# A change to a kernel

A Trainium2 kernel in Tile. Each change is traced through the code before it is run; then its result is given, and at the end why.

## The inputs

From the reference program:

~~~python
D_MODEL = 2048
BATCH = 1
SEQ = 256
DEPTH = 1
DEC_BATCH = 8
DEC_SEQ = 4
PAST_LEN = 2048
PAGE_SIZE = 128
D_MIX = 2 * D_MODEL
D_SSD = D_MIX // 2
SSD_HEAD_DIM = 64
SSD_HEADS = D_SSD // SSD_HEAD_DIM
SSD_GROUPS = 4
SSD_STATE = 128
SSD_CHUNK = 128
CONV_W = 4
CONV_DIM = D_SSD + 2 * SSD_GROUPS * SSD_STATE
D_CM = D_MIX - D_SSD
CM_GROUPS = 16
CM_GROUP_DIM = D_CM // CM_GROUPS
CM_CHUNK = 128
D_FF = -(-(8 * D_MODEL) // (3 * 256)) * 256
D_PLE = 256
D_IN = 2 * D_SSD + 2 * SSD_GROUPS * SSD_STATE + SSD_HEADS + 2 * D_CM
EPS = 1e-6
kernel_name = "hybrid_ssd_chunkmlp_decoder_step"
_first_inputs = setup_inputs
~~~

The reference program's inputs, by name, type and shape:

~~~text
x_prompt: float32 [1, 256, 2048]
x_sample: float32 [8, 4, 2048]
state_ssm: float32 [1, 8, 32, 64, 128]
state_conv: float32 [1, 8, 3, 3072]
p_prompt: float32 [1, 1, 256, 256]
p_sample: float32 [1, 8, 4, 256]
g_mix: float32 [1, 2048]
w_in: float32 [1, 2048, 9248]
conv_w: float32 [1, 4, 3072]
conv_b: float32 [1, 3072]
dt_bias: float32 [1, 32]
a_log: float32 [1, 32]
d_skip: float32 [1, 32]
g_ssd: float32 [1, 2048]
g_cm: float32 [1, 2048]
w_s: float32 [1, 16, 128, 128]
b_s: float32 [1, 16, 128]
w_out: float32 [1, 4096, 2048]
g_ffn: float32 [1, 2048]
w_gate: float32 [1, 2048, 5632]
w_up: float32 [1, 2048, 5632]
w_down: float32 [1, 5632, 2048]
g_pg: float32 [1, 2048]
w_pg: float32 [1, 2048, 2048]
w_ple: float32 [1, 256, 2048]
g_final: float32 [2048]
~~~

## The kernel

This version passes the check below. Parts that the changes do not touch are left out, as marked.

~~~python
import math
from contextlib import ExitStack
import numpy as np
import concourse.bass as bass
import concourse.tile as tile
from concourse import mybir
from concourse._compat import with_exitstack
F32 = mybir.dt.float32
F32R = mybir.dt.float32r
I32 = mybir.dt.int32
AF = mybir.ActivationFunctionType
ALU = mybir.AluOpType
PSUM = bass.MemoryType.PSUM
P = 128
# ... lines 15 to 21 stand in the diff
NVEC = 232
C_T1, C_U, C_I, C_I4, C_RM, C_TS, C_US, C_BM = 0, 128, 256, 384, 416, 424, 552, 680
NCST = 936
@with_exitstack
def hybrid_step(ctx: ExitStack, tc: tile.TileContext, xT, wa, wd, wple, pT, vec, cst, wdt, dtal,
                sconv, h0T, wsT, wsS, bsP, bsS,
                o_y, o_ssmp, o_conv, o_ssms, o_v):
    nc = tc.nc
# ... lines 30 to 39 stand in the diff
        return cp.tile(shape, dt, tag=name, name=name, bufs=bufs)
    def r3(ap, b):
        return ap.rearrange("p (a b) -> p a b", b=b)
    def bc_in(ap, n):
        return ap.unsqueeze(2).to_broadcast([ap.shape[0], ap.shape[1], n])
    def bc_mid(ap, n):
        return ap.unsqueeze(1).to_broadcast([ap.shape[0], n, ap.shape[1]])
    def f32(ap):
        return ap.bitcast(F32)
    def rsqrt_compact(ss, n, eps, name):
        x = small([P, 3], name + "x")
        y = small([P, 3], name + "y")
        t = small([P, 3], name + "t")
        nc.vector.tensor_scalar(x, ss, 1.0 / n, eps, op0=ALU.mult, op1=ALU.add)
        nc.vector.tensor_scalar(t.bitcast(I32), x.bitcast(I32), 1, None, op0=ALU.logical_shift_right)
        nc.vector.tensor_scalar(y.bitcast(I32), t.bitcast(I32), -1, 0x5F3759DF, op0=ALU.mult, op1=ALU.add)
        for _ in range(3):
            nc.vector.tensor_mul(t, y, y)
            nc.vector.scalar_tensor_tensor(t, t, -0.5, x, op0=ALU.mult, op1=ALU.mult)
# ... lines 59 to 80 stand in the diff
    class SumSq:
# ... lines 82 to 95 stand in the diff
        elif const is not None:
            nc.scalar.activation(hi, x, AF.Copy, scale=const)
            nc.vector.scalar_tensor_tensor(lo, x, const, f32(hi), op0=ALU.mult, op1=ALU.subtract)
        else:
            nc.scalar.copy(hi, x)
            nc.vector.tensor_sub(lo, x, f32(hi))
        return hi, lo
    def load(src, k):
        raw = st.tile([P, 2048], F32, tag="raw", name="raw")
        nc.sync.dma_start(raw[:, :k * P], src.rearrange("p k m -> p (k m)"))
        return raw
    def split_w(raw, k0, n):
        w_hi = st.tile([P, 1024], F32R, tag="whi", name="whi")
        w_lo = st.tile([P, 1024], F32R, tag="wlo", name="wlo")
        a, b = w_hi[:, :n * P], w_lo[:, :n * P]
        r = raw[:, k0 * P:(k0 + n) * P]
        nc.scalar.copy(a, r)
        nc.vector.tensor_sub(b, r, f32(a))
        return w_hi, w_lo
    def mm3(ps, w, k, act, first, last):
        hi, lo = act
        wh, wl = w[0][:, k * P:(k + 1) * P], w[1][:, k * P:(k + 1) * P]
# ... lines 118 to 129 stand in the diff
                for i in range(n):
                    mm3(ps, w, i, acts[at], at == 0, at == total - 1)
                    at += 1
        return ps
    vecs = small([P, NVEC], "vec")
    csts = small([P, NCST], "cst")
    dtals = small([P, 64], "dtal")
    scv = small([P, 24, 8, 3], "scv")
    cvo = small([P, 24, 9, 3], "cvo")
    ones = small([P, P], "ones")
    T1, U, ident = (csts[:, c:c + P] for c in (C_T1, C_U, C_I))
    I4 = csts[:, C_I4:C_I4 + 32]
    rmask = csts[:, C_RM:C_RM + 8]
    TsR, UsR = csts[0:32, C_TS:C_TS + P], csts[0:32, C_US:C_US + P]
    Ts, Us = TsR[:, 0:32], UsR[:, 0:32]
# ... lines 145 to 196 stand in the diff
        nc.vector.reciprocal(w, w)
        nc.vector.tensor_mul(w, w, t)
        nc.vector.tensor_mul(s, w, w)
        nc.vector.tensor_scalar_mul(t, s, 1.0 / 17.0)
        for j in (15, 13, 11, 9, 7, 5, 3):
            nc.vector.scalar_tensor_tensor(t, t, 1.0 / j, s, op0=ALU.add, op1=ALU.mult)
        nc.vector.scalar_tensor_tensor(t, t, 1.0, w, op0=ALU.add, op1=ALU.mult)
        nc.vector.tensor_scalar_max(x, x, 0.0)
        nc.vector.scalar_tensor_tensor(dt, t, 2.0, x, op0=ALU.mult, op1=ALU.add)
# ... lines 206 to 211 stand in the diff
        nc.tensor.matmul(ps[:, 64:96], lhsT=UsR, rhs=dtA[0:32, 2], start=True, stop=True)
# ... lines 213 to 226 stand in the diff
        cb = st.tile([P, 315], F32, tag="cbuf", name="cbuf", bufs=2)
        pr, sa = cb[:, 0:259], cb[:, 259:315].rearrange("p (b t) -> p b t", t=7)
        nc.gpsimd.memset(pr[:, 0:3], 0.0)
        nc.gpsimd.tensor_copy(sa[:, :, 0:3], scv[:, i])
        nc.vector.tensor_mul(pr[:, 3:259], ps[:, 0:256], rs[:, 0:256])
        nc.vector.tensor_mul(sa[:, :, 3:7], r3(ps[:, 256:288], 4), r3(rs[:, 256:288], 4))
        nc.gpsimd.tensor_copy(cvo[:, i, 0], pr[:, 256:259])
        nc.gpsimd.tensor_copy(cvo[:, i, 1:9], sa[:, :, 4:7])
# ... lines 235 to 242 stand in the diff
            nc.vector.scalar_tensor_tensor(asm, sa[:, :, j:j + 4], wt[j], asm, op0=ALU.mult, op1=ALU.add)
        nc.scalar.activation(t, a, AF.Tanh)
        nc.vector.scalar_tensor_tensor(a, t, 1.0, a, op0=ALU.add, op1=ALU.mult)
        conv[i] = a
    def ssd_group(g):
        sd = sd_box["pool"]
# ... lines 249 to 382 stand in the diff
        nc.vector.tensor_mul(zr, ps, rs_box["rs"])
        nc.scalar.activation(t, zr, AF.Tanh, scale=0.5)
        nc.vector.scalar_tensor_tensor(zr, t, 1.0, zr, op0=ALU.add, op1=ALU.mult)
# ... lines 386 to 401 stand in the diff
        nc.scalar.activation(t, t, AF.Tanh, scale=GELU_B)
# ... lines 403 to 409 stand in the diff
        v, t = gelu2(ps)
        nv.add(v, scratch=t)
# ... lines 412 to 466 stand in the diff
    def advance(n=1):
        for _ in range(n):
            while side:
                try:
                    next(side[0])
# ... lines 472 to 522 stand in the diff
        ps = mtile([wa[88 + m]], ycat[16:])
# ... lines 524 to 529 stand in the diff
    for half in range(2):
        hid = []
# ... lines 532 to 586 stand in the diff
    c[:, C_T1:C_T1 + P] = i[:, None] <= i[None, :]
    c[:, C_U:C_U + P] = i[:, None] > i[None, :]
    c[:, C_I:C_I + P] = i[:, None] == i[None, :]
    tok = i % 32
    c[:, C_I4:C_I4 + 32] = tok[:, None] == np.arange(32)[None, :]
    c[:, C_RM:C_RM + 8] = (tok // 4)[:, None] == np.arange(8)[None, :]
    a = np.arange(32)
    same = (a[:, None] // 4) == (tok[None, :] // 4)
    c[0:32, C_TS:C_TS + P] = same & (a[:, None] <= tok[None, :])
    c[0:32, C_US:C_US + P] = same & (a[:, None] > tok[None, :])
    c[:, C_BM:C_BM + 256] = ((a[None, :] // 4) == np.arange(8)[:, None]).reshape(1, 256)
    return c
def _tiles(w):
    k, m = w.shape
    return w.reshape(k // P, P, m // P, P).transpose(2, 1, 0, 3)
def _cols(v):
    return v.reshape(-1, P).T
def _layout(a):
    f = {k: np.asarray(v) for k, v in a.items()}
    x = np.concatenate([f["x_prompt"].reshape(256, 2048), f["x_sample"].reshape(32, 2048)])
    p = np.concatenate([f["p_prompt"].reshape(256, 256), f["p_sample"].reshape(32, 256)])
    w_in = f["w_in"][0]
    wi = _tiles(np.concatenate([w_in[:, :5120], w_in[:, 5152:]], axis=1))
# ... lines 610 to 616 stand in the diff
    wple = _tiles(f["w_ple"][0]).reshape(2, 8, P, 2, P).transpose(0, 2, 1, 3, 4).reshape(2, P, 2048)
    cw = f["conv_w"][0].reshape(4, 24, P).transpose(2, 1, 0).reshape(P, 96)
    vec = np.concatenate([_cols(f["g_mix"][0]), _cols(f["g_ffn"][0]), _cols(f["g_pg"][0]), _cols(f["g_final"]),
                          _cols(f["g_ssd"][0]), _cols(f["g_cm"][0]), _cols(np.repeat(f["d_skip"][0], 64)),
                          _cols(f["conv_b"][0]), cw], axis=1)
    dtal = np.broadcast_to(np.concatenate([f["dt_bias"][0], f["a_log"][0]]), (P, 64))
    h0 = f["state_ssm"][0].transpose(3, 0, 1, 2).reshape(P, 2, 4, 4, 512).transpose(3, 1, 0, 2, 4)
    ws = f["w_s"][0]
    bs = f["b_s"][0]
    out = dict(
        xT=x.T.reshape(16, P, NT).transpose(1, 0, 2), wa=wa, wd=wd, wple=wple,
        pT=p.T.reshape(2, P, NT).transpose(1, 0, 2), vec=vec, cst=_consts(),
        wdt=w_in[:, 5120:5152].reshape(16, P, 32).transpose(1, 0, 2), dtal=dtal,
        sconv=f["state_conv"][0].reshape(8, 3, 24, P).transpose(3, 2, 0, 1), h0T=h0,
        wsT=ws.transpose(2, 0, 1), wsS=np.broadcast_to(ws[:, :4, :4], (P, 16, 4, 4)),
        bsP=bs.reshape(1, 2048), bsS=np.broadcast_to(bs[:, :4], (P, 16, 4)),
    )
    return {k: np.ascontiguousarray(v) for k, v in out.items()}
_INS = ["xT", "wa", "wd", "wple", "pT", "vec", "cst", "wdt", "dtal", "sconv", "h0T", "wsT", "wsS", "bsP", "bsS"]
_OUTS = [((P, 16, NT), "float32"), ((P, 2048), "float32"), ((P, 24, 9, 3), "float32"),
         ((4, 2, P, 4, 512), "float32"), ((P, 16, 32), "float32")]
def kernel(**inputs):
# ... lines 639 to 643 left out
    for name in _INS:
        a = lay[name]
        arrays[f"in_{name}_dram"] = a
        args.append(nc.dram_tensor(f"in_{name}_dram", a.shape, mybir.dt.from_np(a.dtype), kind="ExternalInput").ap())
    for i, (shape, dtype) in enumerate(_OUTS):
        dt = mybir.dt.from_np(np.dtype(dtype))
        args.append(nc.dram_tensor(f"out_{i}_dram", shape, dt, kind="ExternalOutput").ap())
# ... lines 651 to 659 left out
    return tuple(np.ascontiguousarray(t) for t in (
        y[:256].reshape(1, 256, 2048), y[256:].reshape(8, 4, 2048), ssm_p, cv[0:1][None], ssm_s, cv[1:][None], vs))
~~~

## The check

Each version is built for the chip and then run in the instruction-level simulator with its race detector on. The run must end, and the outputs must be finite and agree with the reference within bounds. A version can fail by a data race, a semaphore race, a deadlock, NaN or inf, wrong values, a read of memory that it has not written, or a refusal by the build. The simulator fills memory that was never written with NaN and refuses most reads of bytes that still belong to an earlier tile. Tile gives a tile its slot at its first write; tiles of one tag take their slots in the order in which the code first writes them, while other ready work may be reordered; a deadlock over slots is found when the kernel is built. The race detector takes semaphore waits and drains, with what follows from them, as order. Queue order serves between TensorE's matmuls and transposes, except in the row-tile case below; on another engine it does not order a compute instruction's write after an earlier compute instruction's read, whatever the distance. It also counts as data races, when nothing orders them, two engines on one PSUM bank and 32-partition quadrant, reads included; two matmuls from different row tiles of one tiling mode into one bank and quadrant; and two Pool instructions in which different Q7 cores both read or both write the same 16 partitions, the cores being counted from each operand's start partition. A wait on an engine's compute instruction covers its earlier compute instructions. Most reads of SBUF or PSUM bytes last written under another tensor's name are refused, padding included.

## Change 1, to the kernel above

~~~diff
--- before.py
+++ after.py
@@ -15,7 +15,7 @@
 NT = 288
 KD = 16
 EPS = 1e-6
-NSLAB = 80
+NSLAB = 72
 GELU_A = math.sqrt(0.044715)
 GELU_B = math.sqrt(2.0 / math.pi)
 V_MIX, V_FFN, V_PG, V_FIN, V_SSD, V_CM, V_DSK, V_CB, V_CW = 0, 16, 32, 48, 64, 80, 96, 112, 136
@@ -30,10 +30,13 @@
     cp = ctx.enter_context(tc.tile_pool(name="const", bufs=1))
     st = ctx.enter_context(tc.tile_pool(name="stream", bufs=3))
     sp = ctx.enter_context(tc.tile_pool(name="slabs", bufs=NSLAB))
+    box = dict(pool=sp, tag="slab", bufs=NSLAB)
     pa = ctx.enter_context(tc.tile_pool(name="pacc", bufs=3, space=PSUM))
     pb = ctx.enter_context(tc.tile_pool(name="pbig", bufs=5, space=PSUM))
     def slab(dt=F32, name="slab"):
         return sp.tile([P, NT], dt, tag="slab", name=name)
+    def tmp(name):
+        return box["pool"].tile([P, NT], F32, tag=box["tag"], name=name, bufs=box["bufs"])
     def big(name="pb"):
         return pb.tile([P, 512], F32, tag="pb", name=name)
     def small(shape, name, bufs=1, dt=F32):
@@ -59,22 +62,26 @@
             nc.vector.scalar_tensor_tensor(y, t, 1.5, y, op0=ALU.add, op1=ALU.mult)
         return y
     def rep4(pool, ap, eng=None):
-        r = pool.tile([P, P], F32, tag="rep4", name="rep4", bufs=2)
+        r = pool.tile([P, P], F32, tag="rep4", name="rep4", bufs=2 if pool is cp else 5)
         (eng or nc.gpsimd).tensor_copy(r3(r, 32), bc_mid(ap, 4))
         return r
     def rstd_compact(acc, n, eps, name):
+        accs = acc if isinstance(acc, list) else [acc]
         ps = big()
         for c in range(3):
-            lhs = acc[:, c * P:(c + 1) * P] if c < 2 else rep4(cp, acc[:, 256:288], nc.vector)
-            nc.tensor.matmul(ps[:, c:c + 1], lhsT=lhs, rhs=ones[:, 0:1], start=True, stop=True)
+            for i, a in enumerate(accs):
+                lhs = a[:, c * P:(c + 1) * P] if c < 2 else rep4(cp, a[:, 256:288], nc.vector)
+                nc.tensor.matmul(ps[:, c:c + 1], lhsT=lhs, rhs=ones[:, 0:1], start=i == 0, stop=i == len(accs) - 1)
         return rsqrt_compact(ps[:, 0:3], n, eps, name)
-    def bcast_tokens(r):
+    def bcast_tokens(r, keep_psum=False):
         ps = big()
         for c in range(2):
             nc.tensor.matmul(ps[:, c * P:(c + 1) * P], lhsT=r[:, c:c + 1].to_broadcast([P, P]),
                              rhs=ident, start=True, stop=True)
         nc.tensor.matmul(ps[:, 256:288], lhsT=r[0:32, 2:3].to_broadcast([32, P]),
                          rhs=ident[0:32, 0:32], start=True, stop=True)
+        if keep_psum:
+            return ps[:, :NT]
         o = slab(name="rs")
         nc.scalar.copy(o, ps[:, :NT])
         return o
@@ -82,14 +89,15 @@
         def __init__(self):
             self.acc = None
         def add(self, x, scratch=None):
-            s = slab(name="sq") if scratch is None else scratch
+            s = scratch if scratch is not None else tmp("sq") if self.acc is not None else slab(name="sq")
             nc.scalar.activation(s, x, AF.Square)
             if self.acc is None:
                 self.acc = s
             else:
                 nc.gpsimd.tensor_add(self.acc, self.acc, s)
-    def split(x, gain=None, const=None):
-        hi, lo = slab(F32R, "hi"), slab(F32R, "lo")
+    def split(x, gain=None, const=None, make=None):
+        make = make or slab
+        hi, lo = make(F32R, "hi"), make(F32R, "lo")
         if gain is not None:
             nc.scalar.activation(hi, x, AF.Identity, scale=gain)
             nc.vector.scalar_tensor_tensor(lo, x, gain, f32(hi), op0=ALU.mult, op1=ALU.subtract)
@@ -118,12 +126,12 @@
         nc.tensor.matmul(ps, lhsT=wh, rhs=hi, start=first, stop=False)
         nc.tensor.matmul(ps, lhsT=wh, rhs=lo, start=False, stop=False)
         nc.tensor.matmul(ps, lhsT=wl, rhs=hi, start=False, stop=last)
-    def mtile(srcs, acts):
+    def mtile(srcs, acts, loaded=None):
         ps = pa.tile([P, NT], F32, tag="acc", name="acc")
         total, at = len(acts), 0
         for src in srcs:
             k = src.shape[1]
-            raw = load(src, k)
+            raw = loaded.pop(0) if loaded else load(src, k)
             for k0 in range(0, k, 8) if k > 11 else ((0, 6) if k > 8 else (0,)):
                 n = min(8, k - k0) if k > 11 else ((6, k - 6)[k0 > 0] if k > 8 else k)
                 w = split_w(raw, k0, n)
@@ -145,52 +153,82 @@
     bmask = csts[:, C_BM:C_BM + 256]
     def vcol(base, i):
         return vecs[:, base + i:base + i + 1]
+    warm = small([P, 1], "warm")
+    nc.gpsimd.memset(ones, 1.0)
+    nc.scalar.activation(warm, ones[:, 0:1], AF.Exp)
     start = tc.tile_pool(name="start", bufs=1)
     s0 = start.__enter__()
     xin = [s0.tile([P, 4, NT], F32, name=f"xin{q}") for q in range(4)]
     wdts = s0.tile([P, KD, 32], F32, name="wdts")
-    nc.sync.dma_start(vecs, vec)
-    nc.sync.dma_start(xin[0], xT[:, 0:4])
-    for q in range(1, 4):
-        nc.gpsimd.dma_start(xin[q], xT[:, 4 * q:4 * q + 4])
-    nc.gpsimd.dma_start(wdts, wdt)
-    nc.gpsimd.dma_start(csts, cst)
-    nc.gpsimd.dma_start(dtals, dtal)
-    nc.gpsimd.dma_start(scv, sconv)
-    nc.gpsimd.memset(ones, 1.0)
+    gw = s0.tile([P, KD, 32], F32, name="gw")
     cwh = small([P, 120], "cwh")
+    wu = big("warm")
+    for _ in range(14):
+        nc.tensor.matmul(wu[:, 0:P], lhsT=ones, rhs=ones, start=True, stop=True)
+    nc.scalar.dma_start(vecs, vec)
+    first = []
+    for q in range(4):
+        nc.sync.dma_start(xin[q], xT[:, 4 * q:4 * q + 4])
+        raw = st.tile([P, 2048], F32, tag="raw", name="raw")
+        nc.sync.dma_start(raw[:, 0:1024].rearrange("p (m k) -> p m k", m=2),
+                          wa[0:2, :, 4 * q:4 * q + 4].rearrange("m p k j -> p m (k j)"))
+        first.append(raw)
+        if q == 0:
+            nc.sync.dma_start(wdts, wdt)
+    w2 = load(wa[2], KD)
+    nc.sync.dma_start(csts, cst)
+    nc.sync.dma_start(dtals, dtal)
+    nc.sync.dma_start(scv, sconv)
+    xk = [xin[k // 4][:, k % 4] for k in range(KD)]
+    n_act = []
+    ps01 = [pa.tile([P, NT], F32, tag="acc", name="acc") for _ in range(2)]
+    pdt = big("pdt")
+    for q in range(4):
+        n_act += [split(xk[k], gain=vcol(V_MIX, k)) for k in range(4 * q, 4 * q + 4)]
+        w = split_w(first[q], 0, 8)
+        for m in range(2):
+            for k in range(4):
+                mm3(ps01[m], w, 4 * m + k, n_act[4 * q + k], q == 0 and k == 0, q == 3 and k == 3)
+        if q == 0:
+            nc.vector.tensor_mul(gw, wdts, bc_in(vecs[:, V_MIX:V_MIX + 16], 32))
+        for k in range(4):
+            nc.tensor.matmul(pdt[32 * k:32 * k + 32, 0:NT], lhsT=gw[:, 4 * q + k], rhs=xk[4 * q + k],
+                             start=q == 0, stop=q == 3, tile_position=(0, 32 * k))
     nc.vector.tensor_scalar_mul(cwh, vecs[:, V_CB:V_CB + 120], 0.5)
-    xk = [xin[k // 4][:, k % 4] for k in range(KD)]
-    nrm = SumSq()
-    n_act = []
-    for k in range(KD):
-        n_act.append(split(xk[k], gain=vcol(V_MIX, k)))
-        nrm.add(xk[k])
-    gw = s0.tile([P, KD, 32], F32, name="gw")
-    nc.gpsimd.tensor_mul(gw, wdts, bc_in(vecs[:, V_MIX:V_MIX + 16], 32))
-    xrep = s0.tile([P, KD, P], F32, name="xrep")
-    for q in range(4):
-        for r_ in range(4):
-            nc.gpsimd.tensor_copy(xrep[:, 4 * q:4 * q + 4, 32 * r_:32 * r_ + 32], xin[q][:, :, 256:288])
+    def x_sumsq():
+        sq = [s0.tile([P, 4, NT], F32, name=f"sq{q}") for q in range(4)]
+        for q in range(4):
+            nc.scalar.activation(sq[q], xin[q], AF.Square)
+            if q % 2:
+                nc.vector.tensor_add(sq[q - 1], sq[q - 1], sq[q])
+        a = sq[0]
+        nc.vector.tensor_add(a, a, sq[2])
+        nc.vector.tensor_add(a[:, 0:2], a[:, 0:2], a[:, 2:4])
+        nc.vector.tensor_add(a[:, 0], a[:, 0], a[:, 1])
+        return a[:, 0]
     dt = small([P, 3, 32], "dt")
     dtA = small([P, 3, 32], "dtA")
+    dtAh = small([P, 3, 32], "dtAh", dt=F32R)
+    dtAl = small([P, 3, 32], "dtAl", dt=F32R)
+    Ur = small([P, P], "Ur", dt=F32R)
     dec = small([P, 3, 32], "dec")
     Etm = small([P, 2, 32], "Etm")
     dec1 = small([P, 32], "dec1")
     decS = small([P, 8, 32], "decS")
     rs_box = {}
+    def norm_work():
+        rs_box["r"] = rstd_compact(x_sumsq(), 2048.0, EPS, "rm")
     def dt_work():
-        r = rstd_compact(nrm.acc, 2048.0, EPS, "rm")
-        rs_box["rs"] = bcast_tokens(r)
+        df = s0.tile([P, 384], F32, name="dtf")
+        nc.scalar.copy(df[:, 0:NT], pdt[:, 0:NT])
+        nc.vector.tensor_copy(r3(df[:, NT:384], 32), bc_mid(df[:, 256:288], 3))
         pd = big("pd")
         for c in range(3):
-            for k in range(KD):
-                lhs = xk[k][:, c * P:(c + 1) * P] if c < 2 else xrep[:, k]
-                nc.tensor.matmul(pd[:, 32 * c:32 * c + 32], lhsT=lhs, rhs=gw[:, k], start=k == 0, stop=k == KD - 1)
+            nc.tensor.matmul(pd[:, 32 * c:32 * c + 32], lhsT=df[:, c * P:(c + 1) * P], rhs=I4, start=True, stop=True)
         x, t, w, s = (small([P, 3, 32], "dtw" + n) for n in "xtws")
         for c in range(3):
-            nc.vector.scalar_tensor_tensor(x[:, c], pd[:, 32 * c:32 * c + 32], r[:, c:c + 1], dtals[:, 0:32],
-                                           op0=ALU.mult, op1=ALU.add)
+            nc.vector.scalar_tensor_tensor(x[:, c], pd[:, 32 * c:32 * c + 32], rs_box["r"][:, c:c + 1],
+                                           dtals[:, 0:32], op0=ALU.mult, op1=ALU.add)
         nc.vector.scalar_tensor_tensor(t, x, -1.0, x, op0=ALU.mult, op1=ALU.max)
         nc.scalar.activation(t, t, AF.Exp, scale=-1.0)
         nc.vector.tensor_scalar_add(w, t, 2.0)
@@ -206,6 +244,9 @@
         ea = small([P, 32], "ea")
         nc.scalar.activation(ea, dtals[:, 32:64], AF.Exp)
         nc.vector.scalar_tensor_tensor(dtA, dt, -1.0, bc_mid(ea, 3), op0=ALU.mult, op1=ALU.mult)
+        nc.vector.tensor_copy(dtAh, dtA)
+        nc.vector.tensor_sub(dtAl, dtA, f32(dtAh))
+        nc.scalar.copy(Ur, U)
     def decay_work():
         ps = big("pdec")
         nc.tensor.matmul(ps[:, 0:64], lhsT=U, rhs=dtA[:, 0:2], start=True, stop=True)
@@ -213,14 +254,17 @@
         nc.tensor.matmul(ps[:, 96:128], lhsT=T1, rhs=dtA[:, 1], start=True, stop=True)
         nc.tensor.matmul(ps[:, 128:160], lhsT=TsR, rhs=dtA[0:32, 2], start=True, stop=True)
         nc.tensor.matmul(ps[:, 160:192], lhsT=ones, rhs=dtA[:, 1], start=True, stop=True)
+        nc.scalar.activation(dec.rearrange("p a b -> p (a b)"), ps[:, 0:96], AF.Exp)
+        nc.scalar.activation(Etm.rearrange("p a b -> p (a b)"), ps[:, 96:160], AF.Exp)
+        nc.scalar.activation(dec1, ps[:, 160:192], AF.Exp)
+    def decay_sample():
+        ps = big("pdec")
         for b in range(8):
             nc.tensor.matmul(ps[:, 192 + 32 * b:224 + 32 * b], lhsT=rmask[0:32, b:b + 1].to_broadcast([32, P]),
                              rhs=dtA[0:32, 2], start=True, stop=True)
-        nc.scalar.activation(dec.rearrange("p a b -> p (a b)"), ps[:, 0:96], AF.Exp)
-        nc.scalar.activation(Etm.rearrange("p a b -> p (a b)"), ps[:, 96:160], AF.Exp)
-        nc.scalar.activation(dec1, ps[:, 160:192], AF.Exp)
         nc.scalar.activation(decS.rearrange("p a b -> p (a b)"), ps[:, 192:448], AF.Exp)
     sd_box = {}
+    ssd_done = set()
     conv = {}
     def conv_tile(i, ps):
         rs = rs_box["rs"]
@@ -235,8 +279,8 @@
         a, t = slab(name="cva"), slab(name="cvt")
         asm = r3(a[:, 256:288], 4)
         wt = [cwh[:, 24 + 4 * i + j:25 + 4 * i + j] for j in range(4)]
-        nc.vector.tensor_scalar(a[:, 0:256], pr[:, 0:256], wt[0], cwh[:, i:i + 1], op0=ALU.mult, op1=ALU.add)
-        nc.vector.tensor_scalar(asm, sa[:, :, 0:4], wt[0], cwh[:, i:i + 1], op0=ALU.mult, op1=ALU.add)
+        nc.scalar.activation(a[:, 0:256], pr[:, 0:256], AF.Identity, scale=wt[0], bias=cwh[:, i:i + 1])
+        nc.gpsimd.tensor_scalar(asm, sa[:, :, 0:4], wt[0], cwh[:, i:i + 1], op0=ALU.mult, op1=ALU.add)
         for j in range(1, 4):
             nc.vector.scalar_tensor_tensor(a[:, 0:256], pr[:, j:j + 256], wt[j], a[:, 0:256],
                                            op0=ALU.mult, op1=ALU.add)
@@ -249,134 +293,154 @@
         def T(shape, name, bufs=1, dtp=F32):
             return sd.tile(shape, dtp, tag=name, name=name, bufs=bufs)
         xs = [conv[4 * g + j] for j in range(4)]
-        Bf, Cf = conv[16 + g], conv[20 + g]
+        Bf, Cf = conv.pop(16 + g), conv.pop(20 + g)
         hs = slice(8 * g, 8 * g + 8)
+        def cols(ap, c):
+            return ap[:, c * P:(c + 1) * P]
+        def make_R(c, hb):
+            rh, rl = T([P, 512], "Rh", 2, F32R), T([P, 512], "Rl", 1, F32R)
+            k = 8 * g + 4 * hb
+            nc.gpsimd.tensor_mul(r3(rh, P), bc_mid(T1, 4), bc_in(f32(dtAh[:, c, k:k + 4]), P))
+            for i in range(4):
+                nc.scalar.activation(cols(rl, i), T1, AF.Identity, scale=f32(dtAl[:, c, k + i:k + i + 1]))
+            return rh, rl
+        def seg(R):
+            ps = big()
+            nc.tensor.matmul(ps, lhsT=Ur, rhs=R[0], start=True, stop=False)
+            nc.tensor.matmul(ps, lhsT=Ur, rhs=R[1], start=False, stop=True)
+            M = T([P, 512], "M", 4)
+            nc.scalar.activation(M, ps, AF.Exp)
+            return M
+        def mask(M, c):
+            nc.vector.tensor_mul(r3(M, P), r3(M, P), bc_mid(cbm[:, c], 4))
+        def x_tm(src, c):
+            ps = big()
+            for j in range(4):
+                nc.tensor.transpose(cols(ps, j), src[j], ident)
+            xd = T([P, 512], "xdt", 3)
+            nc.vector.tensor_mul(r3(xd, 64), r3(ps, 64), bc_in(dt[:, c, hs], 64))
+            xw = T([P, 512], "xw", 2)
+            nc.gpsimd.tensor_mul(r3(xw, 64), r3(xd, 64), bc_in(dec[:, c, hs], 64))
+            return xd, xw
+        def y_chunk(c, xd, M, yoE):
+            py = big()
+            for j in range(4):
+                for e in range(2):
+                    h = 2 * j + e
+                    nc.tensor.matmul(py[64 * e:64 * e + 64, j * P:(j + 1) * P], lhsT=xd[:, h * 64:h * 64 + 64],
+                                     rhs=cols(M[h // 4], h % 4), start=True, stop=yoE is None)
+                if yoE is not None:
+                    nc.tensor.matmul(cols(py, j), lhsT=cols(yoE, j), rhs=ident, start=False, stop=True)
+            for j in range(4):
+                o = cols(xs[j], c)
+                nc.vector.scalar_tensor_tensor(o, o, vcol(V_DSK, 4 * g + j), cols(py, j), op0=ALU.mult, op1=ALU.add)
+        def scaled(ps, e):
+            o = T([P, 512], "yoE", 1)
+            nc.vector.tensor_mul(r3(o, 64), r3(ps, 64), bc_in(Etm[:, e, hs], 64))
+            return o
+        def new_states(q):
+            for i in range(4):
+                b = 4 * q + i
+                bm = T([P, P], "bm", 4, F32R)
+                nc.scalar.activation(bm, f32(bst), AF.Identity, scale=rmask[:, b:b + 1])
+                ps = big()
+                nc.tensor.matmul(ps, lhsT=bm, rhs=xst, start=True, stop=True)
+                nc.vector.tensor_add(h0[q][:, i], h0[q][:, i], ps)
+            nc.gpsimd.dma_start(o_ssms[g, q], h0[q])
+        def decay_h0(q):
+            for i in range(4):
+                hh = h0[q][:, i]
+                nc.gpsimd.tensor_mul(r3(hh, 64), r3(hh, 64), bc_in(decS[:, 4 * q + i, hs], 64))
         h0 = []
         for q in range(2):
             t = T([P, 4, 512], "h0", 2)
             nc.gpsimd.dma_start(t, h0T[g, q])
             h0.append(t)
+        brep = rep4(sd, Bf[:, 256:288])
+        R0 = [make_R(0, hb) for hb in range(2)]
+        xrep = [rep4(sd, xs[j][:, 256:288]) for j in range(4)]
+        yield
         ps = big()
         for c in range(2):
-            nc.tensor.matmul(ps[:, c * P:(c + 1) * P], lhsT=Bf[:, c * P:(c + 1) * P], rhs=Cf[:, c * P:(c + 1) * P],
-                             start=True, stop=True)
+            nc.tensor.matmul(cols(ps, c), lhsT=cols(Bf, c), rhs=cols(Cf, c), start=True, stop=True)
         nc.tensor.matmul(ps[0:32, 256:288], lhsT=Bf[:, 256:288], rhs=Cf[:, 256:288], start=True, stop=True)
         cbm = T([P, 2, P], "cbm")
         cbs = T([32, 32], "cbs")
         nc.vector.tensor_mul(cbm, r3(ps[:, 0:256], P), bc_mid(T1, 2))
         nc.vector.tensor_mul(cbs, ps[0:32, 256:288], Ts)
+        M0 = [seg(r) for r in R0]
         ps = big()
         for c in range(2):
-            nc.tensor.transpose(ps[:, c * P:(c + 1) * P], Bf[:, c * P:(c + 1) * P], ident)
-        nc.tensor.transpose(ps[:, 256:384], rep4(sd, Bf[:, 256:288]), ident)
+            nc.tensor.transpose(cols(ps, c), cols(Bf, c), ident)
+        nc.tensor.transpose(cols(ps, 2), brep, ident)
         btm = T([P, 256], "btm")
         nc.scalar.copy(btm, ps[:, 0:256])
         bst = T([P, P], "bst", dtp=F32R)
         nc.scalar.copy(bst, ps[:, 256:384])
         nc.vector.tensor_sub(bst[64:128], ps[64:128, 256:384], f32(bst[64:128]))
+        xd0, xw0 = x_tm([cols(x, 0) for x in xs], 0)
+        R1 = [make_R(1, hb) for hb in range(2)]
+        for m in M0:
+            mask(m, 0)
         yield
-        Ms = {}
-        xdt = {}
-        S0 = None
-        for c in range(2):
-            ps = big()
-            for j in range(4):
-                nc.tensor.transpose(ps[:, j * P:(j + 1) * P], xs[j][:, c * P:(c + 1) * P], ident)
-            xd = T([P, 512], "xdt", 2)
-            nc.vector.tensor_mul(r3(xd, 64), r3(ps, 64), bc_in(dt[:, c, hs], 64))
-            xw = T([P, 512], "xw", 1)
-            nc.gpsimd.tensor_mul(r3(xw, 64), r3(xd, 64), bc_in(dec[:, c, hs], 64))
-            xdt[c] = xd
-            for hb in range(2):
-                R = T([P, 512], "R", 2)
-                nc.gpsimd.tensor_mul(r3(R, P), bc_mid(T1, 4), bc_in(dtA[:, c, 8 * g + 4 * hb:8 * g + 4 * hb + 4], P))
-                ps = big()
-                nc.tensor.matmul(ps, lhsT=U, rhs=R, start=True, stop=True)
-                M = T([P, 512], "M", 3)
-                nc.scalar.activation(M, ps, AF.Exp)
-                nc.vector.tensor_mul(r3(M, P), r3(M, P), bc_mid(cbm[:, c], 4))
-                Ms[hb] = M
-            yield
-            yoE = None
-            if c == 1:
-                ps = big()
-                nc.tensor.matmul(ps, lhsT=Cf[:, P:2 * P], rhs=S0, start=True, stop=True)
-                yoE = T([P, 512], "yoE")
-                nc.vector.tensor_mul(r3(yoE, 64), r3(ps, 64), bc_in(Etm[:, 0, hs], 64))
-            ps = big()
-            nc.tensor.matmul(ps, lhsT=btm[:, c * P:(c + 1) * P], rhs=xw, start=True, stop=True)
-            if c == 0:
-                S0 = T([P, 512], "S0")
-                nc.scalar.copy(S0, ps)
-            else:
-                nc.gpsimd.tensor_mul(r3(S0, 64), r3(S0, 64), bc_in(dec1[:, hs], 64))
-                nc.vector.tensor_add(S0, S0, ps)
-                nc.gpsimd.dma_start(o_ssmp[:, 512 * g:512 * g + 512], S0)
-            py = big()
-            for j in range(4):
-                for e in range(2):
-                    h = 2 * j + e
-                    nc.tensor.matmul(py[64 * e:64 * e + 64, j * P:(j + 1) * P], lhsT=xdt[c][:, h * 64:h * 64 + 64],
-                                     rhs=Ms[h // 4][:, (h % 4) * P:(h % 4) * P + P], start=True, stop=c == 0)
-                if c == 1:
-                    nc.tensor.matmul(py[:, j * P:(j + 1) * P], lhsT=yoE[:, j * P:(j + 1) * P], rhs=ident,
-                                     start=False, stop=True)
-            for j in range(4):
-                o = xs[j][:, c * P:(c + 1) * P]
-                nc.vector.scalar_tensor_tensor(o, o, vcol(V_DSK, 4 * g + j), py[:, j * P:(j + 1) * P],
-                                               op0=ALU.mult, op1=ALU.add)
-            yield
+        M1 = [seg(r) for r in R1]
+        xd1, xw1 = x_tm([cols(x, 1) for x in xs], 1)
+        ps = big()
+        nc.tensor.matmul(ps, lhsT=cols(btm, 0), rhs=xw0, start=True, stop=True)
+        S = T([P, 512], "S")
+        nc.scalar.copy(S, ps)
+        for m in M1:
+            mask(m, 1)
         Rs = T([32, 8, 32], "Rs")
         nc.gpsimd.tensor_mul(Rs, bc_mid(Ts, 8), bc_in(dtA[0:32, 2, hs], 32))
+        yield
+        y_chunk(0, xd0, M0, None)
+        ps = big()
+        nc.tensor.matmul(ps, lhsT=cols(Cf, 1), rhs=S, start=True, stop=True)
+        yoE = scaled(ps, 0)
+        nc.gpsimd.tensor_mul(r3(S, 64), r3(S, 64), bc_in(dec1[:, hs], 64))
+        ps = big()
+        nc.tensor.matmul(ps, lhsT=cols(btm, 1), rhs=xw1, start=True, stop=True)
+        nc.vector.tensor_add(S, S, ps)
+        nc.gpsimd.dma_start(o_ssmp[:, 512 * g:512 * g + 512], S)
         ps = big()
         nc.tensor.matmul(ps[0:32, 0:256], lhsT=Us, rhs=Rs.rearrange("p a b -> p (a b)"), start=True, stop=True)
         Msm = T([32, 8, 32], "Msm")
         nc.scalar.activation(Msm.rearrange("p a b -> p (a b)"), ps[0:32, 0:256], AF.Exp)
+        xdr, xwr = x_tm(xrep, 2)
+        Cb = T([P, 8, 32], "Cb")
+        nc.gpsimd.tensor_mul(Cb, bc_mid(Cf[:, 256:288], 8), bmask.rearrange("p (a b) -> p a b", b=32))
         nc.gpsimd.tensor_mul(Msm, Msm, bc_mid(cbs, 8))
-        ps = big()
-        for j in range(4):
-            nc.tensor.transpose(ps[:, j * P:(j + 1) * P], rep4(sd, xs[j][:, 256:288]), ident)
-        xdr = T([P, 512], "xdt", 2)
-        nc.vector.tensor_mul(r3(xdr, 64), r3(ps, 64), bc_in(dt[:, 2, hs], 64))
-        xwr = T([P, 512], "xw", 1)
-        nc.gpsimd.tensor_mul(r3(xwr, 64), r3(xdr, 64), bc_in(dec[:, 2, hs], 64))
+        yield
+        y_chunk(1, xd1, M1, yoE)
+        po = big()
+        for b in (0, 2, 4, 6, 1, 3, 5, 7):
+            q = 32 * (b // 2)
+            nc.tensor.matmul(po[q:q + 32, :], lhsT=Cb[:, b], rhs=h0[b // 4][:, b % 4], start=b % 2 == 0,
+                             stop=b % 2 == 1, tile_position=(0, q))
+        yoS = scaled(po, 1)
         xst = T([P, 512], "xst", dtp=F32R)
         nc.scalar.copy(xst, xwr)
         for q in (32, 96):
             nc.gpsimd.tensor_sub(xst[q:q + 32], xwr[q:q + 32], f32(xst[q:q + 32]))
-        Cb = T([P, 8, 32], "Cb")
-        nc.gpsimd.tensor_mul(Cb, bc_mid(Cf[:, 256:288], 8), bmask.rearrange("p (a b) -> p a b", b=32))
+        decay_h0(0)
         yield
-        po = big()
-        for b in (0, 2, 4, 6, 1, 3, 5, 7):
-            q = 32 * (b // 2)
-            nc.tensor.matmul(po[q:q + 32, :], lhsT=Cb[:, b], rhs=h0[b // 4][:, b % 4], start=b % 2 == 0, stop=b % 2 == 1, tile_position=(0, q))
-        yoS = T([P, 512], "yoE")
-        nc.vector.tensor_mul(r3(yoS, 64), r3(po, 64), bc_in(Etm[:, 1, hs], 64))
         py = big()
         for j in range(4):
             for e in range(2):
                 h = 2 * j + e
                 nc.tensor.matmul(py[64 * e:64 * e + 64, j * 32:j * 32 + 32], lhsT=xdr[0:32, h * 64:h * 64 + 64],
                                  rhs=Msm[:, h], start=True, stop=False, tile_position=(0, 64 * e))
-            nc.tensor.matmul(py[:, j * 32:j * 32 + 32], lhsT=yoS[:, j * P:(j + 1) * P], rhs=I4, start=False, stop=True)
+            nc.tensor.matmul(py[:, j * 32:j * 32 + 32], lhsT=cols(yoS, j), rhs=I4, start=False, stop=True)
         for j in range(4):
             o = xs[j][:, 256:288]
             nc.vector.scalar_tensor_tensor(o, o, vcol(V_DSK, 4 * g + j), py[:, j * 32:j * 32 + 32],
                                            op0=ALU.mult, op1=ALU.add)
+        new_states(0)
+        decay_h0(1)
         yield
-        for q in range(2):
-            for i in range(4):
-                b = 4 * q + i
-                bm = T([P, P], "bm", 2, F32R)
-                nc.vector.tensor_scalar_mul(bm, f32(bst), rmask[:, b:b + 1])
-                ps = big()
-                nc.tensor.matmul(ps, lhsT=bm, rhs=xst, start=True, stop=True)
-                hh = h0[q][:, i]
-                nc.gpsimd.tensor_mul(r3(hh, 64), r3(hh, 64), bc_in(decS[:, b, hs], 64))
-                nc.vector.tensor_add(hh, hh, ps)
-            nc.gpsimd.dma_start(o_ssms[g, q], h0[q])
-            yield
+        new_states(1)
+        ssd_done.add(g)
     ycat = [None] * 32
     def z_tile(i, ps, grp):
         zr, t = slab(name="zr"), slab(name="zt")
@@ -386,16 +450,17 @@
         y = conv[i]
         nc.gpsimd.tensor_mul(y, y, zr)
         grp.add(y, scratch=t)
-    def y_norm(g, grp):
-        r = rstd_compact(grp.acc, 512.0, 4.0 * EPS, "rg")
+    def y_norm_a(g, grp):
+        return g, rstd_compact(grp.acc, 512.0, 4.0 * EPS, "rg")
+    def y_norm_b(g, r):
         rb = bcast_tokens(r)
         for j in range(4):
             i = 4 * g + j
             y = conv.pop(i)
-            nc.gpsimd.tensor_mul(y, y, rb)
+            nc.vector.tensor_mul(y, y, rb)
             ycat[i] = split(y, gain=vcol(V_SSD, i))
     def gelu2(ps):
-        v, t = slab(name="ge"), slab(name="gt")
+        v, t = slab(name="ge"), tmp("gt")
         nc.vector.tensor_mul(v, ps, rs_box["rs"])
         nc.scalar.activation(t, v, AF.Square, scale=GELU_A)
         nc.vector.scalar_tensor_tensor(t, t, 1.0, v, op0=ALU.add, op1=ALU.mult)
@@ -403,7 +468,7 @@
         nc.vector.scalar_tensor_tensor(v, t, 1.0, v, op0=ALU.add, op1=ALU.mult)
         return v, t
     vS = small([P, KD, 32], "vS")
-    sS = small([P, KD, 32], "sS")
+    sS_box = [None]
     vv = {}
     ss = {}
     def v_tile(i, ps, nv):
@@ -412,55 +477,62 @@
         nc.gpsimd.tensor_scalar_mul(vS[:, i], v[:, 256:288], vcol(V_CM, i))
         nc.gpsimd.tensor_scalar_mul(v[:, 0:256], v[:, 0:256], vcol(V_CM, i))
         vv[i] = v
-    def spatial(nv, mp):
+    def spatial_weights(mp):
         bss = mp.tile([P, KD, 4], F32, name="bss")
         wss = mp.tile([P, KD, 4, 4], F32, name="wss")
+        w = mp.tile([P, KD, P], F32, name="wsr")
+        b = mp.tile([P, KD, P], F32, name="bsr")
         nc.gpsimd.dma_start(bss, bsS)
         nc.gpsimd.dma_start(wss, wsS)
-        wsr, bsr = [], []
-        for q in range(4):
-            w = mp.tile([P, 4, P], F32, tag="wsr", name="wsr", bufs=2)
-            nc.gpsimd.dma_start(w, wsT[:, 4 * q:4 * q + 4])
-            nc.gpsimd.tensor_mul(w, w, bc_mid(T1, 4))
-            b = mp.tile([P, 4, P], F32, tag="bsr", name="bsr", bufs=2)
-            nc.gpsimd.dma_start(b, bsP[0:1, 512 * q:512 * q + 512].partition_broadcast(P))
-            wsr.append(w)
-            bsr.append(b)
-            if q == 0:
-                r = rstd_compact(nv.acc, 2048.0, 4.0 * EPS, "rv")
-                rb = bcast_tokens(r)
-                nc.vector.tensor_mul(vS, vS, bc_mid(rb[:, 256:288], KD))
-                nc.gpsimd.dma_start(o_v, vS)
-                v4 = vS.rearrange("p g (b t) -> p g b t", t=4)
-                s4 = sS.rearrange("p g (b t) -> p g b t", t=4)
-                tm = mp.tile([P, KD, 8], F32, name="tm")
-                for t in range(4):
-                    o = s4[:, :, :, t]
-                    for s_ in range(t + 1):
-                        w_ = bc_in(wss[:, :, t, s_], 8)
-                        nc.gpsimd.tensor_mul(tm, v4[:, :, :, s_], w_)
-                        nc.gpsimd.tensor_add(o, tm, o if s_ else bc_in(bss[:, :, t], 8))
-            for gi in range(4):
-                g = 4 * q + gi
-                v = vv.pop(g)
-                ps = big()
-                for c in range(2):
-                    nc.tensor.transpose(ps[:, c * P:(c + 1) * P], v[:, c * P:(c + 1) * P], ident)
-                vt = slab(name="vt")
-                nc.vector.tensor_mul(r3(vt[:, 0:256], P), r3(ps[:, 0:256], P), bc_in(r[:, 0:2], P))
-                ps = big()
-                for c in range(2):
-                    nc.tensor.matmul(ps[:, c * P:(c + 1) * P], lhsT=vt[:, c * P:(c + 1) * P], rhs=w[:, gi],
-                                     start=True, stop=True)
-                s = slab(name="s")
-                nc.vector.tensor_add(r3(s[:, 0:256], P), r3(ps[:, 0:256], P), bc_mid(b[:, gi], 2))
-                ss[g] = s
-                if gi % 2 == 1:
-                    yield
-    def u_tile(i, ps):
-        u, _ = gelu2(ps)
+        nc.gpsimd.dma_start(w, wsT)
+        nc.gpsimd.dma_start(b.rearrange("p a b -> p (a b)"), bsP[0:1].partition_broadcast(P))
+        nc.gpsimd.tensor_mul(w, w, bc_mid(T1, KD))
+        return bss, wss, w, b
+    def spatial(nv, mp, bss, wss, w, b):
+        sS = sS_box[0] = mp.tile([P, KD, 32], F32, name="sS")
+        r = rstd_compact(nv.acc, 2048.0, 4.0 * EPS, "rv")
+        vts = {}
+        def to_tokens(g):
+            v = vv.pop(g)
+            ps = big()
+            for c in range(2):
+                nc.tensor.transpose(ps[:, c * P:(c + 1) * P], v[:, c * P:(c + 1) * P], ident)
+            vts[g] = slab(name="vt")
+            nc.vector.tensor_mul(r3(vts[g][:, 0:256], P), r3(ps[:, 0:256], P), bc_in(r[:, 0:2], P))
+        def mix(g):
+            vt = vts.pop(g)
+            ps = big()
+            for c in range(2):
+                nc.tensor.matmul(ps[:, c * P:(c + 1) * P], lhsT=vt[:, c * P:(c + 1) * P], rhs=w[:, g],
+                                 start=True, stop=True)
+            ss[g] = slab(name="s")
+            nc.vector.tensor_add(r3(ss[g][:, 0:256], P), r3(ps[:, 0:256], P), bc_mid(b[:, g], 2))
+        yield
+        for g in range(2):
+            to_tokens(g)
+        rb = bcast_tokens(r)
+        nc.vector.tensor_mul(vS, vS, bc_mid(rb[:, 256:288], KD))
+        nc.gpsimd.dma_start(o_v, vS)
+        v4 = vS.rearrange("p g (b t) -> p g b t", t=4)
+        s4 = sS.rearrange("p g (b t) -> p g b t", t=4)
+        tm = mp.tile([P, KD, 8], F32, name="tm")
+        for t in range(4):
+            o = s4[:, :, :, t]
+            for s_ in range(t + 1):
+                nc.gpsimd.tensor_mul(tm, v4[:, :, :, s_], bc_in(wss[:, :, t, s_], 8))
+                nc.gpsimd.tensor_add(o, tm, o if s_ else bc_in(bss[:, :, t], 8))
+        yield
+        for g in range(2, KD, 2):
+            mix(g - 2)
+            to_tokens(g)
+            mix(g - 1)
+            to_tokens(g + 1)
+            yield
+        mix(KD - 2)
+        mix(KD - 1)
+    def u_tile(i, u):
         s = ss.pop(i)
-        nc.gpsimd.tensor_copy(s[:, 256:288], sS[:, i])
+        nc.gpsimd.tensor_copy(s[:, 256:288], sS_box[0][:, i])
         nc.gpsimd.tensor_mul(u, u, s)
         ycat[16 + i] = split(u, const=0.5)
     side = []
@@ -472,51 +544,88 @@
                     break
                 except StopIteration:
                     side.pop(0)
-    order = list(range(16, 24)) + list(range(16))
+    order = []
+    for g in range(4):
+        order += [16 + g, 20 + g] + list(range(4 * g, 4 * g + 4))
+    wait = []
     for m, i in enumerate(order):
-        ps = mtile([wa[m]], n_act)
+        ps = ps01[m] if m < 2 else mtile([wa[m]], n_act, [w2] if m == 2 else None)
         if m == 0:
+            norm_work()
+        if m == 2:
+            rs_box["rs"] = bcast_tokens(rs_box["r"])
+        wait.append((i, ps))
+        if m >= 2:
+            for t in wait:
+                conv_tile(*t)
+            wait = []
+        if m == 2:
             dt_work()
-        conv_tile(i, ps)
-        if m == 1:
             start.__exit__(None, None, None)
             sd_pool = tc.tile_pool(name="ssd", bufs=1)
             sd_box["pool"] = sd_pool.__enter__()
+        if m == 3:
             decay_work()
+        if m == 4:
+            decay_sample()
         if i < 16 and i % 4 == 3:
             side.append(ssd_group(i // 4))
         advance(1)
     nc.gpsimd.dma_start(o_conv, cvo)
+    pend = None
     for g in range(4):
         grp = SumSq()
         for j in range(4):
             i = 4 * g + j
             ps = mtile([wa[24 + i]], n_act)
-            advance(2)
-            if j == 3 and g == 3:
-                advance(100)
+            advance(1)
+            while g not in ssd_done:
+                advance(1)
             z_tile(i, ps, grp)
-        y_norm(g, grp)
+            if j == 1 and pend:
+                mid = y_norm_a(*pend)
+            if j == 2 and pend:
+                y_norm_b(*mid)
+        pend = (g, grp)
     advance(100)
+    nv = SumSq()
+    for i in range(2):
+        ps = mtile([wa[56 + i]], n_act)
+        v_tile(i, ps, nv)
+        if i == 0:
+            mid = y_norm_a(*pend)
+    y_norm_b(*mid)
     sd_pool.__exit__(None, None, None)
     hp = ctx.enter_context(tc.tile_pool(name="hp", bufs=1))
     h = hp.tile([P, KD, NT], F32, name="h")
+    mlp_pool = tc.tile_pool(name="mlp", bufs=1)
+    mp = mlp_pool.__enter__()
+    sw = spatial_weights(mp)
+    box.update(pool=hp, tag="tmp", bufs=9)
     for q in range(4):
         nc.gpsimd.dma_start(h[:, 4 * q:4 * q + 4], xT[:, 4 * q:4 * q + 4])
     for m in range(KD):
         ps = mtile([wa[40 + m]], ycat[:16])
         nc.vector.tensor_add(h[:, m], h[:, m], ps)
-    nv = SumSq()
-    for i in range(KD):
+    for i in range(2, KD):
         ps = mtile([wa[56 + i]], n_act)
         v_tile(i, ps, nv)
-    side.append(spatial(nv, hp))
+    side.append(spatial(nv, mp, *sw))
+    us = []
     for i in range(KD):
         ps = mtile([wa[72 + i]], n_act)
+        us.append(gelu2(ps)[0])
         advance(1)
-        if i == 0:
-            advance(1)
-        u_tile(i, ps)
+        while us and ss and i - len(us) + 1 in ss:
+            k = i - len(us) + 1
+            u_tile(k, us.pop(0))
+    advance(100)
+    for k in range(KD - len(us), KD):
+        u_tile(k, us.pop(0))
+    mlp_pool.__exit__(None, None, None)
+    fp = ctx.enter_context(tc.tile_pool(name="ffn", bufs=12))
+    def extra(dt, name):
+        return fp.tile([P, NT], dt, tag="extra", name=name)
     nf = SumSq()
     f_act = []
     for m in range(KD):
@@ -524,6 +633,23 @@
         nc.vector.tensor_add(h[:, m], h[:, m], ps)
         f_act.append(split(h[:, m], gain=vcol(V_FFN, m)))
         nf.add(h[:, m])
+    ple = []
+    def embedding():
+        pin = hp.tile([P, 2, NT], F32, name="pin")
+        nc.gpsimd.dma_start(pin, pT)
+        p_act = [split(pin[:, k]) for k in range(2)]
+        for q in range(2):
+            raw = st.tile([P, 2048], F32, tag="raw", name="raw")
+            nc.sync.dma_start(raw, wple[q])
+            for c in range(2):
+                w = split_w(raw, 8 * c, 8)
+                for j in range(4):
+                    ps = big()[:, 0:NT]
+                    for k in range(2):
+                        mm3(ps, w, 2 * j + k, p_act[k], k == 0, k == 1)
+                    o = slab(name="ple")
+                    nc.scalar.copy(o, ps)
+                    ple.append(o)
     ng = SumSq()
     g_act = []
     rs = None
@@ -532,55 +658,60 @@
         for m in range(22):
             mm = 22 * half + m
             pg = mtile([wa[104 + 2 * mm]], f_act)
+            pu = None
             if rs is None:
-                rs = bcast_tokens(rstd_compact(nf.acc, 2048.0, EPS, "rf"))
-            G, t, u = slab(name="G"), slab(name="Gt"), slab(name="Up")
+                r = rstd_compact(nf.acc, 2048.0, EPS, "rf")
+                pu = mtile([wa[105 + 2 * mm]], f_act)
+                rs = bcast_tokens(r)
+            G, t, u = tmp("G"), tmp("Gt"), tmp("Up")
             nc.vector.tensor_mul(G, pg, rs)
             nc.scalar.activation(t, G, AF.Tanh, scale=0.5)
             nc.vector.scalar_tensor_tensor(G, t, 1.0, G, op0=ALU.add, op1=ALU.mult)
-            pu = mtile([wa[105 + 2 * mm]], f_act)
+            if pu is None:
+                pu = mtile([wa[105 + 2 * mm]], f_act)
             nc.vector.scalar_tensor_tensor(u, pu, 0.5, rs, op0=ALU.mult, op1=ALU.mult)
             nc.gpsimd.tensor_mul(u, u, G)
-            hid.append(split(u))
+            hid.append(split(u, make=extra if m >= 16 else None))
         for m in range(KD):
             ps = mtile([wd[half, m, :, 0:11], wd[half, m, :, 11:22]], hid)
             nc.vector.tensor_add(h[:, m], h[:, m], ps)
             if half == 1:
                 g_act.append(split(h[:, m], gain=vcol(V_PG, m)))
                 ng.add(h[:, m])
-    pin = hp.tile([P, 2, NT], F32, name="pin")
-    nc.gpsimd.dma_start(pin, pT)
-    p_act = [split(pin[:, k]) for k in range(2)]
-    ple = []
-    for q in range(2):
-        raw = st.tile([P, 2048], F32, tag="raw", name="raw")
-        nc.sync.dma_start(raw, wple[q])
-        for c in range(2):
-            w = split_w(raw, 8 * c, 8)
-            for j in range(4):
-                ps = pa.tile([P, NT], F32, tag="acc", name="acc")
-                for k in range(2):
-                    mm3(ps, w, 2 * j + k, p_act[k], k == 0, k == 1)
-                o = slab(name="ple")
-                nc.scalar.copy(o, ps)
-                ple.append(o)
+                if m == 9:
+                    embedding()
     no = SumSq()
-    rs = None
+    wait, rs = [], None
     for m in range(KD):
-        ps = mtile([wa[192 + m]], g_act)
+        wait.append(mtile([wa[192 + m]], g_act))
+        if m == 0:
+            r = rstd_compact(ng.acc, 2048.0, EPS, "rp")
+            continue
         if rs is None:
-            rs = bcast_tokens(rstd_compact(ng.acc, 2048.0, EPS, "rp"))
-        G = slab(name="pgG")
-        nc.vector.tensor_mul(G, ps, rs)
-        nc.scalar.activation(G, G, AF.Tanh, scale=0.5)
-        nc.vector.scalar_tensor_tensor(G, G, 1.0, ple[m], op0=ALU.add, op1=ALU.mult)
-        nc.vector.scalar_tensor_tensor(h[:, m], G, 0.5, h[:, m], op0=ALU.mult, op1=ALU.add)
-        no.add(h[:, m], scratch=G)
-    rs = bcast_tokens(rstd_compact(no.acc, 2048.0, EPS, "ro"))
-    for m in range(KD):
-        nc.vector.scalar_tensor_tensor(h[:, m], h[:, m], vcol(V_FIN, m), rs, op0=ALU.mult, op1=ALU.mult)
-        if m % 2 == 1:
-            nc.sync.dma_start(o_y[:, m - 1:m + 1], h[:, m - 1:m + 1])
+            rs = bcast_tokens(r)
+        for k in range(m + 1 - len(wait), m + 1):
+            ps = wait.pop(0)
+            G = tmp("pgG")
+            nc.vector.tensor_mul(G, ps, rs)
+            nc.scalar.activation(G, G, AF.Tanh, scale=0.5)
+            nc.vector.scalar_tensor_tensor(G, G, 1.0, ple[k], op0=ALU.add, op1=ALU.mult)
+            nc.vector.scalar_tensor_tensor(h[:, k], G, 0.5, h[:, k], op0=ALU.mult, op1=ALU.add)
+            if k < KD - 1:
+                no.add(h[:, k], scratch=G)
+            else:
+                nc.scalar.activation(G, h[:, k], AF.Square)
+            nc.gpsimd.tensor_scalar_mul(h[:, k], h[:, k], vcol(V_FIN, k))
+    r = rstd_compact([no.acc, G], 2048.0, EPS, "ro")
+    rs = bcast_tokens(r, keep_psum=True)
+    rp = slab(name="rsb")
+    nc.scalar.copy(rp, rs)
+    for q in range(8):
+        hq = h[:, 2 * q:2 * q + 2]
+        if q % 3 == 2:
+            nc.gpsimd.tensor_mul(hq, hq, bc_mid(rp, 2))
+        else:
+            nc.vector.tensor_mul(hq, hq, bc_mid(rs, 2))
+        (nc.sync if q % 2 else nc.scalar).dma_start(o_y[:, 2 * q:2 * q + 2], hq)
 def _consts():
     c = np.zeros((P, NCST), np.float32)
     i = np.arange(P)
@@ -610,7 +741,8 @@
     z, xbc, u, v = wi[0:16], wi[16:40], wi[40:56], wi[56:72]
     wo = f["w_out"][0]
     gu = np.stack([_tiles(f["w_gate"][0]), _tiles(f["w_up"][0])], axis=1).reshape(88, P, 16, P)
-    wa = np.concatenate([xbc[16:], xbc[:16], z, _tiles(wo[:2048]), v, u, _tiles(wo[2048:]), gu,
+    xbc = xbc[[t for g in range(4) for t in [16 + g, 20 + g] + list(range(4 * g, 4 * g + 4))]]
+    wa = np.concatenate([xbc, z, _tiles(wo[:2048]), v, u, _tiles(wo[2048:]), gu,
                          _tiles(f["w_pg"][0])])
     dn = f["w_down"][0]
     wd = np.stack([_tiles(dn[:2816]), _tiles(dn[2816:])])
~~~

### Trace

**Step 1, the diff in order.**
- `NSLAB` 80 → 72; `box`/`tmp` route scratch to a slab or, later, to tag `tmp` (9).
- `rep4` bufs 5 in `sd`; `rstd_compact` takes a list; `bcast_tokens` can return PSUM; `split` takes `make`; `mtile` takes `loaded`.
- Start-up: Exp warm-up, 14 unread matmuls, input tiles on the sync queue, `ps01`, `pdt` in four column tiles, `x_sumsq`.
- `dt_work` sums `pdt` through `I4`; new `dtAh`, `dtAl`, `Ur`; `decay_sample` split off.
- `conv_tile`: first tap on ScalarE and Pool.
- `ssd_group` reordered; tags `Rh` 2, `Rl` 1, `M` 4, `xdt` 3, `xw` 2, `bm` 4.
- `y_norm` split in two; spatial weights whole in pool `mlp`; `u_tile` deferred.
- FFN: pool `ffn` (12), `embedding` inside the second down loop, new tail.
- Host: `xbc` permuted.

**Step 2, first weights.** `raw[:, 0:1024]` viewed as [P,2,512] takes `wa[0:2, :, 4q:4q+4]`, also [P,2,512]. `split_w(first[q], 0, 8)` reads exactly 1024 columns, and `mm3(..., 4 * m + k, ...)` indexes m=1, k=3 as block 7. Starts fall at q=0,k=0 and stops at q=3,k=3, each m in its own bank. Five raws use 3 slots: the fourth waits for `split_w(first[0])`, which needs only raw 0 and a fresh `whi`/`wlo`. No cycle forms.

**Step 3, `pdt`.** Does one group's start clear another's bits? Output rows 32k..32k+31 are one quadrant per k, and the Trainium skill's PSUM page makes the cleared region bank × quadrants written, so each k is independent. All four quadrants are written before `scalar.copy(df[:, 0:NT], pdt[:, 0:NT])`. `df` columns 288:384 come from three repeats of 256:288, so all 384 are written. With `I4`, row p contributes to head p%32, which adds the four partial sums. The value equals the old 16-step sum.

**Step 4, `x_sumsq`.** sq0+=sq1, sq2+=sq3, sq0+=sq2, then blocks 0:2 += 2:4, then 0 += 1: all 16 k-tiles enter once. `norm_work` runs at m=0, the bcast at m=2, and tiles 0 and 1 wait until then. Three `acc` banks hold m=0,1,2; `conv_tile` frees them before m=3.

**Step 5, host order.** `order` is 16+g, 20+g, 4g..4g+3 and `xbc` uses the same list, so `wa[m]` matches tile i. The group's six conv tiles exist when it is appended at m=5; `decay_sample` ran at m=4.

**Step 6, SBUF bytes.** Const: vec 928, cst 3744, dtal 256, scv 2304, cvo 2592, ones 512, warm 32, cwh 480, dt/dtA/dtAh/dtAl 1536, Ur 512, dec 384, Etm 256, dec1 128, decS 1024, dtw 1536, ea 128, vS 2048, rep4 1024, six norm triples 576: 20000. Stream 49152 + cbuf 2560; slabs 72·1152 = 82944. Base 154656.
`ssd`: 13 tiles of 2048 (Rh2 Rl1 M4 xdt3 xw2 yoE1) 26624; bm 2048; h0 16384; cbm 1024; cbs 128; btm 1024; bst 512; S 2048; Rs 1024; Msm 1024; xst 2048; Cb 1024; rep4 2560: 57472. Sum 212128 against 224−16, about 208 KiB (about 212,800 bytes). It fits by about 700 bytes. `start` needs 42496. `hp` (18432+10368+2304) with `mlp` 20224 is 51328, and with `ffn` 13824 is 44928; all under about 58,100.

**Step 7, `Rl` with one buffer.** `make_R(0,1)` writes `rl` before `seg(R0[0])` in the code. The second `rl` waits for the first seg's matmul, which needs `Ur`, `Rh`0, `Rl`0 and a `pb` bank. No earlier `pb` tile depends on the second `rl`. ScalarE's weight splits can be scheduled ahead, since they are of other tags and other ready work may be reordered. `M` 4 holds M0 and M1; `yoE` is read by `y_chunk(1)` before `scaled(po, 1)` writes it.

**Step 8, SSD values.** `xrep` copies the sample columns at the start, before any write to `xs`. `x_tm(...,1)` precedes `y_chunk(1)`, and `y_chunk(0)` touches only chunk 0. S is used for `yoE` before its decay by `dec1`. `po` reads `h0` before `decay_h0`, and `new_states` adds after the decay; both match the old order. `Ur` is 0/1, exact; dtA is split high/low. In `py` each j's start comes after the previous j's group has closed, so cleared bits do no harm. `while g not in ssd_done` ends because `advance` steps through `side`.

**Step 9, slabs, first half.** At the last `y_norm_b`: n_act 32, rs 1, ycat 24, conv 4, v0, v1, nv.acc give 64; with rb 65. Each split adds two and frees one; the peak is 70. In the u phase v→vt→s is balanced and each u adds one, at most 33+32+rb, plus transients: below 72. At i=2, ss={0,1} and us={0,1,2}, so k=0 and 1 pair correctly.

**Step 10, slabs, FFN.** Gates: f_act 32 + hid 32 (m<16) + rs. Second down loop at m=9: hid 32, g_act 20, ng.acc 1 = 53; p_act 4 gives 57; ple0..14 gives 72. ple15 waits for p_act, whose last readers are that tile's own matmuls into a `pb` bank: it is released. Then 69; m=10 gives 71; m=11's `hi` takes 72 and `lo` has no slot. Is this a cycle? hid is freed after m=15's matmuls. Those need `raw`/`whi`/`wlo` and `acc` banks, freed by `tensor_add(h[:, m], h[:, m], ps)`, which touches no slab. The squares use tag `tmp`. That work is ready and can pass the blocked `lo`; then 32 slots return. The wait ends.

**Step 11, tail and operands.** `rstd_compact([no.acc, G])` accumulates per column, start at i=0 and stop at i=1; the squares precede the gain multiply. VectorE takes one PSUM input (`rs`), Pool uses the SBUF copy `rp`, as the Trainium skill's PSUM page requires. The ScalarE copy and VectorE reads share a bank, and Tile orders that pair. Pool's `tensor_scalar` on `asm` is all SBUF.

**Step 12, weighing.** No fault was followed to its end. The riskiest places are m=11 in the second down loop, closed by the slab-free `tensor_add(h[:, m], ...)`, and the SBUF margin of about 700 bytes. The forecast is a pass, with a slot deadlock as the main alternative.

Verdict before the run: it passes the check (chance of passing: 77 in 100).

### Result

The version passed the check.

## Why change 1 passed

A near version deadlocked:

~~~text
DeadlockException: Deadlock detected!
Tile lo_4551 (needed by I-4553, InstTensorScalarPtr from kernel.py::103) is waiting for a slot of tag 'slab' of pool 'slabs' (bufs=68); all of that tag's slots are held by cva_2881, ge_4427, ge_4517, gt_4428, hi_126, hi_130, hi_134, hi_138, hi_175, hi_179, hi_183, hi_187, hi_223, hi_227, hi_231, hi_235, hi_271, hi_275, hi_279, hi_283, hi_3654, hi_3659, hi_3664, hi_3669, hi_3968, hi_3973, hi_3978, hi_3983, hi_4282, hi_4287, hi_4292, hi_4297, hi_4535, hi_4540, hi_4545, hi_4550, lo_127, lo_131, lo_135, lo_139, lo_176, lo_180, lo_184, lo_188, lo_224, lo_228, lo_232, lo_236, lo_272, lo_276, lo_280, [cut]
[cut]
~~~

From that version to this one:

~~~diff
--- before.py
+++ after.py
@@ -16,5 +16,5 @@
 KD = 16
 EPS = 1e-6
-NSLAB = 68
+NSLAB = 72
 GELU_A = math.sqrt(0.044715)
 GELU_B = math.sqrt(2.0 / math.pi)
@@ -299,5 +299,5 @@
             return ap[:, c * P:(c + 1) * P]
         def make_R(c, hb):
-            rh, rl = T([P, 512], "Rh", 2, F32R), T([P, 512], "Rl", 2, F32R)
+            rh, rl = T([P, 512], "Rh", 2, F32R), T([P, 512], "Rl", 1, F32R)
             k = 8 * g + 4 * hb
             nc.gpsimd.tensor_mul(r3(rh, P), bc_mid(T1, 4), bc_in(f32(dtAh[:, c, k:k + 4]), P))
@@ -336,5 +336,5 @@
                 nc.vector.scalar_tensor_tensor(o, o, vcol(V_DSK, 4 * g + j), cols(py, j), op0=ALU.mult, op1=ALU.add)
         def scaled(ps, e):
-            o = T([P, 512], "yoE", 2)
+            o = T([P, 512], "yoE", 1)
             nc.vector.tensor_mul(r3(o, 64), r3(ps, 64), bc_in(Etm[:, e, hs], 64))
             return o
~~~

The tightest place found is the last `y_norm_b(*mid)`, called after two v tiles. Slots of tag `slab` that must coexist when the fourth `lo` is written:
- 32 for `n_act` and 1 for `rs_box["rs"]`;
- 24 for the twelve earlier `ycat` pairs;
- 7 for this group's four `hi` and three `lo`;
- 1 for the `conv` tile being split;
- 3 for the two `ge` tiles and the `gt` tile kept as `nv.acc`.

That is 68, and the new `lo` makes 69. The near version had `NSLAB = 68`. Its message fits: `lo_4551` waits while `cva_2881`, `ge_4427`, `ge_4517`, `gt_4428` and `hi_4550` hold slots. `cva_2881` cannot go, because `lo_4551`'s own instruction reads it. The `hi`/`lo` pairs and `ge` tiles await later matmuls or transposes. `NSLAB = 72` leaves three slots.

The four added slots cost 4·1152 = 4608 bytes per partition. Cutting `Rl` and `yoE` from 2 buffers to 1 returns 4096, so the `ssd` stage totals 212128 of about 212,800 bytes. With the old depths it would be 216224, too much (not run). One buffer suffices: the second `Rl` waits only for the first `seg`, and `y_chunk(1, xd1, M1, yoE)` reads `yoE` before `scaled(po, 1)` refills it.

The deciding rule, that a tile needs a free slot of its tag at its first write, comes from the stated check and the message.

On a chip. No chip run of this version is shown, and a pass in the simulator leaves that open.

The trace in hindsight. The forecast was right. Step 9 decided it, by counting slabs across the last `y_norm_b` against 72; step 6 supplied the space, and its 212128 recounts correctly.

Step 9 is false in "the peak is 70": `rb`'s last reader is the fourth `tensor_mul(y, y, rb)`, ahead of the fourth split, so 69 slots are needed, as the message's full 68 plus `lo_4551` agrees.

Step 12 ranked m=11 of the second down loop riskiest; the near version's message shows the earlier place binding. The pass settles the step 7 doubt about `Rl` and the step 10 doubt about the waiting `lo`: the build found no cycle. No step rested on left-out lines.

To carry over. When a change lowers a pool's slot count and also lets one stage's tiles live into the next, count the tiles alive at each overlap, including the source of the split under way, and add up in bytes what the extra slots cost.
